# A change to a kernel

A Trainium2 kernel in Tile for eight cores. Each change is traced through the code before it is run; then its result is given, and at the end why.

## The inputs

From the reference program:

~~~python
D_MODEL = 1024
BATCH = 1
SEQ = 256
DEPTH = 2
D_FF = 2816
CHUNK = 128
A_GROUPS = 4
A_GROUP_CH = 128
A_HALF = A_GROUPS * A_GROUP_CH
N_HEADS = 8
HEAD_DIM = 64
ATT_W = N_HEADS * HEAD_DIM
IDX_HEADS = 8
IDX_DIM = 64
TOPK_MAX = 256
Q_BLOCK = 128
ROPE_THETA = 10000.0
EPS = 1e-6
SPLIT_SIZES = (A_HALF, A_HALF, ATT_W, ATT_W, ATT_W, IDX_HEADS * IDX_DIM, IDX_DIM, IDX_HEADS, D_MODEL, D_MODEL)
SPLIT_POINTS = tuple(int(v) for v in np.cumsum(SPLIT_SIZES)[:-1])
N_IN = int(sum(SPLIT_SIZES))
kernel_name = "hybrid_gmlp_dsa_macaron"
_drawn_inputs = setup_float32
def setup_float32(seed: int = 0) -> dict:
    key = jax.random.key(0)
    ks = jax.random.split(key, 20)
    f32 = jnp.float32
    def nrm(k, shape, scale):
        return jax.random.normal(k, shape, f32) * scale
    def gain(k, shape):
        return 1.0 + 0.05 * jax.random.normal(k, shape, f32)
    return {
        "x": jax.random.normal(ks[0], (BATCH, SEQ, D_MODEL), f32),
        "ffn1_norm": gain(ks[1], (DEPTH, D_MODEL)),
        "ffn1_w_gu": nrm(ks[2], (DEPTH, D_MODEL, 2 * D_FF), D_MODEL ** -0.5),
        "ffn1_w_down": nrm(ks[3], (DEPTH, D_FF, D_MODEL), D_FF ** -0.5),
        "mix_norm": gain(ks[4], (DEPTH, D_MODEL)),
        "w_in": nrm(ks[5], (DEPTH, D_MODEL, N_IN), D_MODEL ** -0.5),
        "b_gate": nrm(ks[6], (DEPTH, 2 * D_MODEL), 0.02),
        "gmlp_ln_g": gain(ks[7], (DEPTH, A_HALF)),
        "gmlp_ln_b": nrm(ks[8], (DEPTH, A_HALF), 0.02),
        "gmlp_w_s": nrm(ks[9], (DEPTH, A_GROUPS, CHUNK, CHUNK), 0.5 * CHUNK ** -0.5),
        "gmlp_b_s": 1.0 + 0.1 * jax.random.normal(ks[10], (DEPTH, A_GROUPS, CHUNK), f32),
        "w_pa": nrm(ks[11], (DEPTH, A_HALF, D_MODEL), A_HALF ** -0.5),
        "w_pb": nrm(ks[12], (DEPTH, ATT_W, D_MODEL), ATT_W ** -0.5),
        "w_out": nrm(ks[13], (DEPTH, D_MODEL, D_MODEL), D_MODEL ** -0.5),
        "ffn2_norm": gain(ks[14], (DEPTH, D_MODEL)),
        "ffn2_w_gu": nrm(ks[15], (DEPTH, D_MODEL, 2 * D_FF), D_MODEL ** -0.5),
        "ffn2_w_down": nrm(ks[16], (DEPTH, D_FF, D_MODEL), D_FF ** -0.5),
        "final_norm": gain(ks[17], (D_MODEL,)),
    }
def setup_float32(seed=0):
    import zlib
    import numpy as np
    out = dict(_drawn_inputs(seed))
    spreads = {}
    factors = {'b_gate': 8.0, 'gmlp_ln_g': 5.261, 'gmlp_ln_b': 8.0}
    for name, (base, spread) in spreads.items():
        noise = np.random.default_rng([zlib.crc32(name.encode()), seed]).standard_normal(out[name].shape)
        drawn = base * np.exp(spread * noise) if base else spread * noise
        out[name] = __import__('jax').numpy.asarray(drawn.astype(out[name].dtype))
    for name, factor in factors.items():
        out[name] = (out[name] * factor).astype(out[name].dtype)
    return out
def setup_inputs():
    return {k: jnp.asarray(v).astype(jnp.bfloat16) for k, v in setup_float32(0).items()}
~~~

## The kernel

This version passes the check below.

~~~python
from contextlib import ExitStack
import numpy as np
import ml_dtypes
from concourse import bass, mybir
BF = mybir.dt.bfloat16
F32 = mybir.dt.float32
AF = mybir.ActivationFunctionType
OP = mybir.AluOpType
AX = mybir.AxisListType
ALL = [list(range(8))]
C8 = ("core_a", "core_b", "hbm")
C4 = ("core_a", "core_b")
D, T, L, FF = 1024, 256, 2, 2816
FS = FF // 8
NEG = -1.0e30
SENT = -3.0e38
EPS = 1e-6
ATT = 64 ** -0.5
MT = [(0, 128), (128, 128), (256, 96)]
GC = 0.7978845608028654
GK = 0.044715
def input_shard_spec():
    return {
        "mix_norm": (None, C8),
        "ffn2_norm": (None, C8),
        "final_norm": (C8,),
        "ffn1_w_down": (None, C8, None),
        "ffn2_w_down": (None, C8, None),
        "gmlp_ln_g": (None, C8),
        "gmlp_ln_b": (None, C8),
        "gmlp_w_s": (None, C4, None, None),
        "gmlp_b_s": (None, C4, None),
        "w_pa": (None, None, C8),
        "w_pb": (None, None, C8),
        "w_out": (None, None, C8),
    }
def _tables():
    bf = ml_dtypes.bfloat16
    p = np.arange(128)
    t = np.arange(T, dtype=np.float64)
    inv = 10000.0 ** (-(2.0 * (p % 32)) / 64.0)
    ang = inv[:, None] * t[None, :]
    cos = np.cos(ang)
    sin = np.sin(ang) * np.where((p % 64) < 32, -1.0, 1.0)[:, None]
    ident = np.eye(128)
    sel = np.zeros((128, 2, 8))
    for g in range(2):
        sel[p, g, g * 4 + p // 32] = 1.0
    cf = np.concatenate([cos, sin, ident, sel.reshape(128, 16)], axis=1).astype(np.float32)
    perm = np.zeros((128, 128))
    swap = (p // 64) * 64 + ((p % 64) + 32) % 64
    perm[swap, p] = 1.0
    delta = (p[:, None] % 32 == np.arange(32)[None, :]).astype(np.float64)
    tril = np.tril(np.ones((128, 128)))
    rep = np.zeros((128, 128))
    rep[p % 32, p] = 1.0
    ones = np.tile(np.array([[1.0 / D, 4.0 / D]]), (128, 1))
    cb = np.concatenate([ident, perm, delta, ones, tril, rep], axis=1).astype(bf)
    s = np.arange(T)
    cz = np.zeros((8, 32, T), np.float32)
    for r in range(8):
        tok = np.concatenate([c * 128 + r * 16 + np.arange(16) for c in range(2)])
        cz[r] = np.where(s[None, :] <= tok[:, None], 0.0, NEG)
    return cf, cb, cz
def kernel(tc, ins, outs):
    nc = tc.nc
    PE, DVE, ACT, POOL, SP = nc.tensor, nc.vector, nc.scalar, nc.gpsimd, nc.sync
    cf_np, cb_np, cz_np = _tables()
    cf_d = nc.inline_tensor(cf_np, name="cf_tab")
    cb_d = nc.inline_tensor(cb_np, name="cb_tab")
    cz_d = nc.inline_tensor(cz_np, name="cz_tab")
    out = outs[0]
    pid_sp = SP.partition_id()
    pid_v = DVE.partition_id()
    ET = mybir.EngineType
    with ExitStack() as es:
        P = es.enter_context(tc.sbuf_pool(name="persist", bufs=1))
        WP = es.enter_context(tc.sbuf_pool(name="wts", bufs=2))
        W2 = es.enter_context(tc.sbuf_pool(name="work", bufs=2))
        PS = es.enter_context(tc.psum_pool(name="ps", bufs=2))
        es.enter_context(tc.manual_schedule(engines={ET.PE, ET.DVE, ET.Activation, ET.Pool, ET.SP}))
        def dep(inst, on):
            tc.add_manual_dep(inst.ins, on.ins.name, mybir.DependencyInfo(
                mybir.DependencyClass.Sync, mybir.DependencyReason.DATA), reason="pace")
        queue = []
        def enq(cost, o, i, **kw):
            queue.append((cost, o, i, kw))
        def pump(budget, after=None):
            while queue and budget > 0:
                c, o, i, kw = queue.pop(0)
                q = SP.dma_start(o, i, **kw)
                if after is not None:
                    dep(q, after)
                budget -= c
        wgu, wd, mw = {}, {}, [{} for _ in range(L)]
        def plan_gu(f, l, parts=(0, 1), step=2):
            if (f, l) not in wgu:
                wgu[f, l] = WP.tile([128, 8, 2, FS], BF, name="wgu")
            t = wgu[f, l]
            src = ins[f"ffn{f}_w_gu"][l].rearrange("(k p) (g c) -> p k g c", p=128, g=2)
            for q in parts:
                for kh in range(0, 8, step):
                    enq(.275 * step, t[:, kh:kh + step, q, :], src[:, kh:kh + step, q, bass.ds(pid_sp * FS, FS)])
        def plan_d(f, l):
            t = WP.tile([128, 3, D], BF, name="wd")
            wd[f, l] = t
            src = ins[f"ffn{f}_w_down"][l]
            for j, (o, m) in enumerate(MT):
                enq(0.75, t[0:m, j, :], src[o:o + m, :])
        def w1(l, nm, shape, dt=BF):
            t = WP.tile(shape, dt, name=nm, bufs=1)
            mw[l][nm] = t
            return t
        def plan_qk1(l):
            wi = ins["w_in"][l].rearrange("(k p) n -> p k n", p=128)
            t = w1(l, "qk1", [128, 8, 128])
            enq(.75, t[:, :, 0:64], wi[:, :, bass.ds(pid_sp * 64 + 2560, 64)])
            enq(.75, t[:, :, 64:128], wi[:, :, 3072:3136])
        def plan_mix1(l):
            wi = ins["w_in"][l].rearrange("(k p) n -> p k n", p=128)
            t = w1(l, "wi", [128, 8, 8])
            enq(.45, t[:], wi[:, :, 3136:3144])
            t = w1(l, "vvu", [128, 8, 192])
            enq(.75, t[:, :, 0:64], wi[:, :, bass.ds(pid_sp * 64 + 512, 64)])
            enq(.75, t[:, :, 64:128], wi[:, :, bass.ds(pid_sp * 64, 64)])
            enq(.75, t[:, :, 128:192], wi[:, :, bass.ds(pid_sp * 64 + 2048, 64)])
            t = w1(l, "qk2", [128, 8, 128])
            enq(.75, t[:, :, 0:64], wi[:, :, bass.ds(pid_sp * 64 + 1024, 64)])
            enq(.75, t[:, :, 64:128], wi[:, :, bass.ds(pid_sp * 64 + 1536, 64)])
        def plan_g(l):
            wi = ins["w_in"][l].rearrange("(k p) n -> p k n", p=128)
            t = w1(l, "g", [128, 8, 2, 128])
            for j in range(2):
                for k in range(0, 8, 4):
                    enq(.75, t[:, k:k + 4, j, :], wi[:, k:k + 4, bass.ds(pid_sp * 128 + 3144 + j * 1024, 128)])
        def plan_small(l):
            t = w1(l, "ws", [128, 128])
            enq(.2, t[:], ins["gmlp_w_s"][l, 0])
            t = w1(l, "bs", [128, 1])
            enq(.06, t[:], ins["gmlp_b_s"][l].rearrange("o p -> p o"), allow_slow_non_contiguous=True)
            t = w1(l, "lng", [128, 2, 64])
            enq(.1, t[:, 0, :], ins["gmlp_ln_g"][l:l + 1, :].broadcast_to([128, 64]))
            enq(.1, t[:, 1, :], ins["gmlp_ln_b"][l:l + 1, :].broadcast_to([128, 64]))
            t = w1(l, "bg", [128, 2])
            for j in range(2):
                enq(.06, t[:, j:j + 1], ins["b_gate"][l:l + 1, bass.ds(pid_sp * 128 + j * 1024, 128)].rearrange("o p -> p o"), allow_slow_non_contiguous=True)
        def plan_mix3(l):
            pa = w1(l, "pa", [64, 8, 128])
            pb = w1(l, "pb", [64, 8, 128])
            wo = w1(l, "wo", [128, 8, 128])
            enq(.75, pa[:], ins["w_pa"][l].rearrange("(r p) n -> p r n", p=64))
            enq(.75, pb[:], ins["w_pb"][l].rearrange("(r p) n -> p r n", p=64))
            wos = ins["w_out"][l].rearrange("(r p) n -> p r n", p=128)
            for k in range(0, 8, 4):
                enq(.75, wo[:, k:k + 4], wos[:, k:k + 4])
        xin = P.tile([128, 2, D], BF, name="xin")
        cb = P.tile([128, cb_np.shape[1]], BF, name="cb")
        identb, permb = cb[:, 0:128], cb[:, 128:256]
        delta32, onesb, trilb, repb = cb[:, 256:288], cb[:, 288:290], cb[:, 290:418], cb[:, 418:546]
        g0 = P.tile([8, 128], BF, name="g0")
        SP.dma_start(xin[:, 0, :], ins["x"][0, 0:128, :])
        SP.dma_start(cb[:, 0:128], cb_d[:, 0:128])
        SP.dma_start(g0[:], ins["ffn1_norm"][0].rearrange("(k p) -> k p", p=128))
        SP.dma_start(xin[:, 1, :], ins["x"][0, 128:256, :])
        plan_gu(1, 0)
        pump(99)
        plan_d(1, 0)
        pump(99)
        SP.dma_start(cb[:, 128:546], cb_d[:, 128:546])
        xown = P.tile([128, 2, 128], BF, name="xown")
        SP.dma_start(xown[:], ins["x"][0].rearrange("(c p) f -> p c f", p=128)[:, :, bass.ds(pid_sp * 128, 128)])
        gains = P.tile([128, 7], BF, name="gains")
        for j, nm in ((2, "mix_norm"), (4, "ffn2_norm")):
            SP.dma_start(gains[:, j:j + 2], ins[nm].rearrange("l p -> p l"), allow_slow_non_contiguous=True)
        SP.dma_start(gains[:, 1:2], ins["ffn1_norm"][1:2, bass.ds(pid_sp * 128, 128)].rearrange("l p -> p l"), allow_slow_non_contiguous=True)
        SP.dma_start(gains[:, 6:7], ins["final_norm"].rearrange("(p o) -> p o", o=1), allow_slow_non_contiguous=True)
        cf = P.tile([128, cf_np.shape[1]], F32, name="cf")
        cosT, sinT, identf = cf[:, 0:256], cf[:, 256:512], cf[:, 512:640]
        sel = cf[:, 640:656].rearrange("p (g h) -> p g h", g=2)
        cz = P.tile([32, T], F32, name="cz")
        plan_qk1(0)
        enq(1.0, cf[:], cf_d[:, :])
        enq(.2, cz[:], cz_d[bass.ds(pid_sp, 1), :, :].rearrange("o p s -> (o p) s"))
        pump(99)
        plan_mix1(0)
        warm_t = P.tile([128, 512], BF, name="warm")
        POOL.memset(warm_t[:], 0.0)
        mhalf = P.tile([128, 2], F32, name="mhalf")
        DVE.memset(mhalf[:], -0.5)
        hids = [P.tile([128, 384], BF, name=f"hid{h}") for h in range(2)]
        for t in hids:
            POOL.memset(t[:, FS:384], 0.0)
        gainf = P.tile([128, 7], F32, name="gainf")
        lnsc = P.tile([128, 4], F32, name="lnsc")
        for j in range(4):
            DVE.memset(lnsc[:, j:j + 1], (-1.0 if j % 2 == 0 else 1.0) / 512)
        gainh = P.tile([128, 7], F32, name="gainh")
        xT = P.tile([128, 2, 128], F32, name="xT")
        xTg = P.tile([128, 2, 128], F32, name="xTg")
        xgt = [P.tile([128, 8, 128], BF, name=f"xg{i}") for i in range(4)]
        NX = 6 * L
        ssg = [P.tile([128, 8, 1], F32, name=f"ssg{i}") for i in range(NX)]
        rst = [P.tile([128, 8, 128], BF, name=f"rs{i}") for i in range(4)]
        qx = P.tile([128, 8, 2, 16], BF, name="qx")
        qxa = P.tile([128, 8, 2, 16], BF, name="qxa")
        kag = P.tile([128, 8, T], BF, name="kag")
        vag = P.tile([128, 8, 128], BF, name="vag")
        lst = P.tile([128, 8, 4], F32, name="lst")
        uag = P.tile([64, 8, T], BF, name="uag")
        oag = [P.tile([64, 8, 4, 32], BF, name=f"oag{g}") for g in range(2)]
        zag = [P.tile([128, 8, 128], BF, name=f"zag{h}") for h in range(2)]
        shared = xgt + ssg + rst + [qx, qxa, kag, vag, lst, uag] + oag + zag
        nex = 2 * NX + 4 * L + L * 10
        cc = es.enter_context(tc.collective(
            replica_groups=ALL, sems=nex, shared_outs=[t[:] for t in shared]))
        sems = list(cc.sems)
        def bcast(dst, src, dst_tile, repeat=None, rearrange=None, sizes=None):
            s = sems.pop(0)
            inc = cc.remote_dma_broadcast_einops(dst, src, remote_sem=s, repeat=repeat, rearrange=rearrange, sizes=sizes)
            cc.wait_inc(s, inc, acquire=[dst_tile[:]])
        act = ACT.activation
        cnt = [0]
        def warm(n, cols=512, after=None):
            ps = PS.tile([128, 512], F32, name="w", bufs=1)
            for _ in range(n):
                i = PE.matmul(ps[:, 0:cols], warm_t[:, 0:128], warm_t[:, 0:cols], start=True, stop=True)
                if after is not None:
                    dep(i, after)
        def publish(h, ps, half, gi, final=False):
            o = Src()
            o.n = cnt[0]
            cnt[0] += 1
            o.x = xgt[o.n % 4]
            gs = gainh if half else gainf
            coef = 0.5 if half else 1.0
            o.x4 = 0 if gi in (2, 3, 6) else 1
            xb = W2.tile([128, 128], BF, name="xb", bufs=3)
            o.xb = DVE.scalar_tensor_tensor(xb[:], ps[:], gs[:, gi:gi + 1], xTg[:, h, :], OP.mult, OP.add)
            if final:
                pt = PS.tile([128, 128], BF, name="c")
                PE.transpose(pt[:], xb[:], identb)
            else:
                bcast(o.x[:], xb[:], o.x, repeat="R p f -> S p R f")
            DVE.scalar_tensor_tensor(xT[:, h, :], ps[:], coef, xT[:, h, :], OP.mult, OP.add)
            o.sq = W2.tile([128, 128], BF, name="sq")
            act(o.sq[:], xT[:, h, :], AF.Square)
            if final:
                xb = W2.tile([128, 128], BF, name="xbT", bufs=2)
                DVE.tensor_copy(xb[:], pt[:])
                bcast(o.x[:], xb[:], o.x, repeat="R p f -> S p R f")
            return o
        def publish2(o):
            p1 = PS.tile([128, 1], F32, name="c")
            PE.matmul(p1[:], o.sq[:], onesb[:, o.x4:o.x4 + 1], start=True, stop=True)
            ss = W2.tile([128, 1], F32, name="ss", bufs=3)
            DVE.tensor_scalar(ss[:], p1[:], (4.0 if o.x4 else 1.0) * EPS / 8, None, OP.add)
            n = o.n
            bcast(ssg[n][:], ss[:], ssg[n], repeat="R p f -> S p R f")
            def ssq():
                v = W2.tile([128, 1], F32, name="v", bufs=3)
                DVE.tensor_reduce(v[:], ssg[n][:, :, 0], AX.X, OP.add)
                return v
            o.ssq = ssq
        def regain(gnext):
            act(xTg[:], xT[:], AF.Copy, scale=gainf[:, gnext:gnext + 1])
        class Src:
            pass
        def rstd(o):
            v = o.ssq()
            r = W2.tile([128, 1], F32, name="r", bufs=4)
            POOL.tensor_tensor(r[:], v[:], mhalf[:, 0:1], OP.pow)
            return r
        def rbc(r, dst):
            ps = PS.tile([128, 128], F32, name="c")
            PE.matmul(ps[:], r[:].broadcast_to([128, 128]), identf, start=True, stop=True)
            act(dst, ps[:], AF.Copy)
        def ffn(f, l, S, gi, ri, final=False, pumps=(0, 0, 0, 0), first=None, pre_mix=lambda: None):
            wg, w_d = wgu[f, l], wd[f, l]
            st8 = [Src(), Src()]
            def dgr(h):
                o = st8[h]
                o.dg = W2.tile([128, 128], BF, name="dgr")
                DVE.tensor_scalar(o.dg[:], identb, o.r[:], o.r[:], OP.mult, OP.mult)
            def gmm(h):
                o = st8[h]
                o.pg = PS.tile([128, FS], F32, name="a")
                for k in range(8):
                    i = PE.matmul(o.pg[:], S[h].x[:, k, :], wg[:, k, 0, :], start=k == 0, stop=k == 7)
                    if k == 0:
                        first = i
                return first
            def umm(h):
                o = st8[h]
                o.pu = PS.tile([128, FS], F32, name="b", bufs=1)
                for k in range(8):
                    i = PE.matmul(o.pu[:], S[h].x[:, k, :], wg[:, k, 1, :], start=k == 0, stop=k == 7)
                return i
            def gate(h):
                o = st8[h]
                th = W2.tile([128, FS], BF, name="th")
                act(th[:], o.pg[:], AF.Tanh, scale=o.r[:])
                o.a = W2.tile([128, FS], F32, name="a")
                DVE.scalar_tensor_tensor(o.a[:], th[:], 1.0, o.pg[:], OP.add, OP.mult)
            def hid(h):
                o = st8[h]
                DVE.tensor_tensor(hids[h][:, 0:FS], o.pu[:], o.a[:], OP.mult)
            def tr(h, eng):
                o = st8[h]
                pt = PS.tile([128, 3, 128], F32, name="c")
                for j in range(3):
                    PE.matmul(pt[:, j, :], hids[h][:, j * 128:j * 128 + 128], o.dg[:], start=True, stop=True)
                o.hT = W2.tile([128, 3, 128], BF, name="hT")
                if eng is ACT:
                    act(o.hT[:], pt[:], AF.Copy)
                else:
                    DVE.tensor_copy(o.hT[:], pt[:])
            def down(h, q):
                o = st8[h]
                if q == 0:
                    o.st = W2.tile([128, 8, 128], BF, name="st")
                pd = PS.tile([128, 4, 128], F32, name="d")
                for ft in range(4):
                    fo = (q * 4 + ft) * 128
                    for j, (c0, m) in enumerate(MT):
                        i = PE.matmul(pd[:, ft, :], w_d[0:m, j, fo:fo + 128], o.hT[0:m, j, :], start=j == 0, stop=j == 2)
                if q == 0:
                    act(o.st[:, 0:4, :], pd[:], AF.Copy)
                else:
                    DVE.tensor_copy(o.st[:, 4:8, :], pd[:])
                    rr = rst[(ri * 2 + h) % 4]
                    bcast(rr[:], o.st[:], rr, rearrange="R p S f -> S p R f")
                return i
            def summ(h):
                rr = rst[(ri * 2 + h) % 4]
                ps = PS.tile([128, 128], F32, name="c")
                for k in range(8):
                    PE.matmul(ps[:], identb, rr[:, k, :], start=k == 0, stop=k == 7)
                return publish(h, ps, False, gi, final)
            st8[0].r = rstd(S[0])
            i = gmm(0)
            pump(pumps[0], i)
            if first:
                st8[1].r = rstd(S[1])
                gmm(1)
                gate(0)
                dgr(0)
                umm(0)
                hid(0)
                gate(1)
                dgr(1)
                umm(1)
                tr(0, ACT)
                first()
            else:
                umm(0)
                gate(0)
                dgr(0)
                st8[1].r = rstd(S[1])
                regain(gi)
                gmm(1)
                hid(0)
                tr(0, ACT)
                gate(1)
                umm(1)
                dgr(1)
            down(0, 0)
            hid(1)
            tr(1, DVE)
            i = down(0, 1)
            pump(pumps[1], i)
            down(1, 0)
            i = down(1, 1)
            pump(pumps[2], i)
            pre_mix()
            warm(4)
            o0 = summ(0)
            o1 = summ(1)
            publish2(o0)
            publish2(o1)
            warm(3)
            return [o0, o1]
        def swap_w(l):
            m = mw[l]
            m["qk1s"] = WP.tile([128, 8, 128], BF, name="qk1s", bufs=1)
            sw = m["qk1s"][:].rearrange("p k (b h c) -> p (k b) h c", b=2, h=2)
            so = m["qk1"][:].rearrange("p k (b h c) -> p (k b) h c", b=2, h=2)
            for q in range(2):
                DVE.tensor_copy(sw[:, :, q, :], so[:, :, 1 - q, :])
        def setup(l):
            m = mw[l]
            wm = W2.tile([128, 128], BF, name="wm")
            DVE.tensor_tensor(wm[:], m["ws"][:], trilb, OP.mult)
            pw = PS.tile([128, 128], BF, name="c")
            PE.transpose(pw[:], wm[:], identb)
            m["wsT"] = WP.tile([128, 128], BF, name="wsT", bufs=1)
            act(m["wsT"][:], pw[:], AF.Copy)
            m["bgf"] = WP.tile([128, 2], F32, name="bgf", bufs=1)
            DVE.tensor_scalar(m["bgf"][:], m["bg"][:], 0.5, None, OP.mult)
            m["bsf"] = WP.tile([128, 1], F32, name="bsf", bufs=1)
            DVE.tensor_scalar(m["bsf"][:], m["bs"][:], 0.5, None, OP.mult)
            m["lnf"] = WP.tile([128, 2, 64], F32, name="lnf", bufs=1)
            DVE.tensor_scalar(m["lnf"][:], m["lng"][:], 0.5, None, OP.mult)
        def mixer(l, S, gi, pumps):
            m = mw[l]
            R1 = W2.tile([128, 2, 128], BF, name="R1", bufs=1)
            QK = W2.tile([128, 2, 128], BF, name="QK", bufs=1)
            rb = W2.tile([128, 2, 128], F32, name="rb", bufs=1)
            hown = W2.tile([128, 8, 4, 2, 16], BF, name="hown", bufs=1)
            vt = W2.tile([128, 2, 64], BF, name="vt", bufs=1)
            ls = W2.tile([128, 2, 2], F32, name="ls", bufs=1)
            yy = W2.tile([128, 2, 128], F32, name="yy", bufs=1)
            r, xs_, x2_, y_ = [None] * 2, [None] * 2, [None] * 2, [None] * 2
            first_mm = [None]
            def qkmm(w, h, tag="a"):
                pa = PS.tile([128, 128], F32, name=tag, bufs=1 if tag == "b" else 2)
                for k in range(8):
                    i = PE.matmul(pa[:], w[:, k, :], S[h].x[:, k, :], start=k == 0, stop=k == 7)
                    if k == 0:
                        first_mm[0] = i
                return pa
            def cs(tab, h):
                return tab[:, h * 128:h * 128 + 128]
            def index_q(h):
                pa = qkmm(m["qk1"], h)
                i0 = first_mm[0]
                pb = qkmm(m["qk1s"], h, "b")
                t1 = W2.tile([128, 128], F32, name="t1")
                t2 = W2.tile([128, 128], F32, name="t2")
                DVE.tensor_tensor(t1[:], pa[:], cs(cosT, h), OP.mult)
                DVE.tensor_tensor(t2[:], pb[:], cs(sinT, h), OP.mult)
                DVE.tensor_tensor(R1[0:64, h, :], t1[0:64], t2[0:64], OP.add)
                return (t1, t2), i0
            def index_k(h, t):
                t1, t2 = t
                DVE.tensor_tensor(t1[64:128], t1[64:128], t2[64:128], OP.add)
                DVE.tensor_tensor(R1[64:128, h, :], t1[64:128], rb[64:128, h, :], OP.mult)
            def vvu(h):
                pv = PS.tile([128, 192], F32, name="d")
                for k in range(8):
                    PE.matmul(pv[:], S[h].x[:, k, :], m["vvu"][:, k, :], start=k == 0, stop=k == 7)
                return pv
            def vvu_ev(h, pv):
                xs_[h] = W2.tile([128, 128], F32, name="gx")
                act(xs_[h][:], pv[:, 0:128], AF.Copy, scale=r[h][:])
                x2_[h] = W2.tile([128, 128], F32, name="gx2")
                act(x2_[h][:], pv[:, 0:128], AF.Square, scale=r[h][:])
                act(vt[:, h, :], pv[:, 128:192], AF.Copy, scale=r[h][:])
            def gelu1(h):
                x, x2 = xs_[h], x2_[h]
                DVE.scalar_tensor_tensor(x2[:], x2[:], 1.0 / GK, x[:], OP.add, OP.mult)
                y_[h] = W2.tile([128, 128], F32, name="gth")
                act(y_[h][:], x2[:], AF.Tanh, scale=GC * GK)
            def gelu2(h):
                th = y_[h]
                y_[h] = yy[:, h, :]
                DVE.scalar_tensor_tensor(yy[:, h, :], th[:], 1.0, xs_[h][:], OP.add, OP.mult)
                jk = W2.tile([128, 64], F32, name="jk2")
                act(jk[:], yy[:, h, 0:64], AF.Copy, accum_out=ls[:, h, 0:1])
                act(jk[:], yy[:, h, 0:64], AF.Square, accum_out=ls[:, h, 1:2])
            def own(h):
                DVE.tensor_copy(hown[:, :, :, h, :], S[h].x[:, :, bass.ds(pid_v * 16, 16)].unsqueeze(2).broadcast_to([128, 8, 4, 16]))
            def qk_evict(h, pa):
                xf = W2.tile([128, 128], F32, name="xf")
                act(xf[:], pa[:], AF.Copy)
                xs = W2.tile([128, 128], BF, name="xs")
                act(xs[:], pa[:], AF.Copy)
                return xf, xs
            def qk_perm(xs):
                pb = PS.tile([128, 128], F32, name="b", bufs=1)
                PE.matmul(pb[:], permb, xs[:], start=True, stop=True)
                pf = W2.tile([128, 128], F32, name="pf")
                act(pf[:], pb[:], AF.Copy)
                return pf
            def qk_fin(h, xf, pf):
                POOL.tensor_tensor(xf[:], xf[:], cs(cosT, h), OP.mult)
                POOL.tensor_tensor(pf[:], pf[:], cs(sinT, h), OP.mult)
                POOL.tensor_tensor(xf[:], xf[:], pf[:], OP.add)
                POOL.tensor_tensor(QK[:, h, :], xf[:], rb[:, h, :], OP.mult)
            r[0] = rstd(S[0])
            ta, i = index_q(0)
            pump(pumps[0], i)
            rbc(r[0], rb[:, 0, :])
            r[1] = rstd(S[1])
            index_k(0, ta)
            tb, _ = index_q(1)
            bcast(qx[64:128], R1[0:64].rearrange("p c (s q) -> p c s q", s=8), qx, rearrange="R p c S q -> S p R c q")
            rbc(r[1], rb[:, 1, :])
            pvA = vvu(0)
            own(0)
            own(1)
            index_k(1, tb)
            vvu_ev(0, pvA)
            pvB = vvu(1)
            pwi = PS.tile([128, 8], F32, name="c")
            for k in range(8):
                PE.matmul(pwi[:], hown[:, k].rearrange("p g c q -> p (g c q)"), m["wi"][:, k, :], start=k == 0, stop=k == 7)
            Wg = W2.tile([128, 2, 32], BF, name="Wg", bufs=1)
            wcol = W2.tile([128, 2], F32, name="wcol", bufs=1)
            for g in range(2):
                jk = W2.tile([128, 8], F32, name="jk")
                DVE.scalar_tensor_tensor(jk[:], pwi[:], 1.0, sel[:, g, :], OP.mult, OP.mult, accum_out=wcol[:, g:g + 1])
            for g in range(2):
                DVE.tensor_scalar(Wg[:, g, :], delta32, wcol[:, g:g + 1], None, OP.mult)
            gelu1(0)
            kif = R1[64:128].rearrange("p c t -> p (c t)")
            qf = qx[64:128].rearrange("p r c q -> p (r c q)")
            rl = W2.tile([128, 2, T], BF, name="rl", bufs=1)
            psc = []
            for g in range(2):
                p_ = PS.tile([128, T], F32, name="a")
                PE.matmul(p_[:], qf[:, g * 128:g * 128 + 128], kif, start=True, stop=True)
                psc.append(p_)
            act(rl[:, 0, :], psc[0][:], AF.Relu)
            DVE.tensor_scalar(rl[:, 1, :], psc[1][:], 0.0, None, OP.max)
            vvu_ev(1, pvB)
            paA = qkmm(m["qk2"], 0, "d")
            gelu1(1)
            pss = PS.tile([32, T], F32, name="c")
            for g in range(2):
                PE.matmul(pss[:], Wg[:, g, :], rl[:, g, :], start=g == 0, stop=g == 1)
            work = W2.tile([32, T], F32, name="wk", bufs=1)
            DVE.tensor_tensor(work[:], pss[:], cz[:], OP.add)
            paB = qkmm(m["qk2"], 1, "d")
            xfA, xsA = qk_evict(0, paA)
            pfA = qk_perm(xsA)
            xfB, xsB = qk_evict(1, paB)
            pfB = qk_perm(xsB)
            qk_fin(0, xfA, pfA)
            gelu2(0)
            gelu2(1)
            bcast(lst[:], ls[:].rearrange("p h c -> p (h c)"), lst, repeat="R p f -> S p R f")
            qk_fin(1, xfB, pfB)
            bcast(qxa[64:128], QK[0:64].rearrange("p c (s q) -> p c s q", s=8), qxa, rearrange="R p c S q -> S p R c q")
            bcast(kag[64:128], QK[64:128].rearrange("p c t -> p (c t)"), kag, repeat="R p f -> S p R f")
            bcast(vag[:], vt[:].rearrange("p c d -> p (c d)"), vag, repeat="R p f -> S p R f")
            tg = []
            def gates(j):
                p_ = PS.tile([128, 2, 128], F32, name="a")
                for h in range(2):
                    for k in range(8):
                        PE.matmul(p_[:, h, :], m["g"][:, k, j, :], S[h].x[:, k, :], start=k == 0, stop=k == 7)
                gs = W2.tile([128, 2, 128], F32, name="gs")
                act(gs[:], p_[:], AF.Copy)
                th = W2.tile([128, 2, 128], F32, name=f"tg{j}", bufs=1)
                tg.append((gs, th))
            def gates_fin():
                for j in range(2):
                    gs, th = tg[j]
                    POOL.tensor_tensor(gs[:], gs[:], rb[:], OP.mult)
            st4 = W2.tile([128, 4], F32, name="st4")
            st42 = st4[:].rearrange("p (h c) -> p h c", h=2)
            m2 = W2.tile([128, 2], F32, name="m2")
            lr = W2.tile([128, 2], F32, name="lr")
            nb = W2.tile([128, 2], F32, name="nb")
            uT = W2.tile([64, 2, 128], BF, name="uT", bufs=1)
            vf = W2.tile([128, 2, 64], F32, name="vf", bufs=1)
            vn = W2.tile([128, 2, 64], BF, name="vn", bufs=1)
            def ln_rs():
                POOL.tensor_tensor(lr[:], m2[:], mhalf[:], OP.pow)
                POOL.tensor_tensor(nb[:], st42[:, :, 0], lr[:], OP.mult)
                for h in range(2):
                    act(vf[:, h, :], yy[:, h, 0:64], AF.Identity, scale=lr[:, h:h + 1], bias=nb[:, h:h + 1])
                    POOL.tensor_tensor(vf[:, h, :], vf[:, h, :], m["lnf"][:, 0, :], OP.mult)
                    POOL.tensor_tensor(vn[:, h, :], vf[:, h, :], m["lnf"][:, 1, :], OP.add)
            def mix(h):
                pm = PS.tile([128, 64], F32, name="a")
                PE.matmul(pm[:], m["wsT"][:], vn[:, h, :], start=True, stop=True)
                ub = W2.tile([128, 64], BF, name="ub")
                DVE.scalar_tensor_tensor(ub[:], pm[:], m["bsf"][:], yy[:, h, 64:128], OP.add, OP.mult)
                pu = PS.tile([64, 128], BF, name="c")
                PE.transpose(pu[:], ub[:], identb)
                act(uT[:, h, :], pu[:], AF.Copy)
            def uag_send():
                bcast(uag[:], uT[:].rearrange("p h t -> p (h t)"), uag, repeat="R p f -> S p R f")
            psA = [None, None]
            def heads(g):
                psA[g] = PS.tile([128, T], F32, name="d")
                for j in range(4):
                    h8 = g * 4 + j
                    PE.matmul(psA[g][j * 32:j * 32 + 32, :], qxa[64:128, h8].rearrange("p c q -> p (c q)"), kag[64:128, h8, :],
                              start=True, stop=False, skip_group_check=True)
            fill = {
                0: [lambda: gates(0)],
                1: [lambda: gates(1)],
                3: [lambda: heads(0)],
                4: [lambda: heads(1)],
                6: [lambda: DVE.tensor_reduce(st4[:], lst[:].rearrange("p r c -> p c r"), AX.X, OP.add)],
                7: [lambda: DVE.tensor_tensor(st4[:], st4[:], lnsc[:], OP.mult)],
                8: [lambda: DVE.tensor_tensor(m2[:], st42[:, :, 0], st42[:, :, 0], OP.mult)],
                9: [lambda: DVE.tensor_tensor(m2[:], st42[:, :, 1], m2[:], OP.subtract)],
                10: [lambda: DVE.tensor_scalar(m2[:], m2[:], 0.0, 4 * EPS, OP.max, OP.add), ln_rs],
                11: [lambda: regain(gi)],
                14: [lambda: mix(0)],
                15: [lambda: mix(1), uag_send, gates_fin],
            }
            step = 0
            for it in range(8):
                m8 = W2.tile([32, 8], F32, name="m8")
                i = DVE.max(m8[:], work[:])
                pump(pumps[1], i)
                for f_ in fill.get(step, ()):
                    f_()
                step += 1
                i = DVE.match_replace(work[:], m8[:], work[:], SENT)
                if 4 <= it <= 6:
                    warm(2, after=i)
                for f_ in fill.get(step, ()):
                    f_()
                step += 1
            for g in range(2):
                PE.matmul(psA[g][:], repb[0:32], czb[:], start=False, stop=False, skip_group_check=True)
            mkb = W2.tile([32, T], BF, name="mkb", bufs=1)
            i = DVE.tensor_scalar(mkb[:], work[:], -2.0e38, NEG, OP.is_gt, OP.mult)
            for g in range(2):
                PE.matmul(psA[g][:], repb[0:32], mkb[:], start=False, stop=True, skip_group_check=True)
            for j in range(2):
                act(tg[j][1][:], tg[j][0][:], AF.Tanh, scale=0.5, bias=m["bgf"][:, j:j + 1])
            prs = []
            for g in range(2):
                mx = W2.tile([128, 1], F32, name="mx")
                DVE.tensor_reduce(mx[:], psA[g][:], AX.X, OP.max)
                nm = W2.tile([128, 1], F32, name="nm")
                DVE.tensor_scalar(nm[:], mx[:], -ATT, None, OP.mult)
                pr = W2.tile([128, T], BF, name="pr")
                sme = W2.tile([128, 1], F32, name="sme")
                act(pr[:], psA[g][:], AF.Exp, scale=ATT, bias=nm[:], accum_out=sme[:])
                prs.append((pr, sme))
            dgs = []
            for g in range(2):
                rc = W2.tile([128, 1], F32, name="rc")
                DVE.reciprocal(rc[:], prs[g][1][:])
                dg = W2.tile([128, 128], BF, name="dg")
                i = DVE.tensor_scalar(dg[:], identb, rc[:], None, OP.mult)
                dgs.append(dg)
                if g == 0:
                    pump(pumps[2], i)
            pTs = []
            for g in range(2):
                pt = PS.tile([128, 2, 128], F32, name="a")
                for j in range(2):
                    PE.matmul(pt[:, j, :], prs[g][0][:, j * 128:j * 128 + 128], dgs[g][:], start=True, stop=True)
                pT = W2.tile([128, 2, 128], BF, name="pT")
                if g == 0:
                    act(pT[:], pt[:], AF.Copy)
                else:
                    DVE.tensor_copy(pT[:], pt[:])
                pTs.append(pT)
            for g in range(2):
                po = PS.tile([64, 4, 32], F32, name="d")
                for j in range(4):
                    for kb in range(2):
                        PE.matmul(po[:, j, :], vag[:, g * 4 + j, kb * 64:kb * 64 + 64], pTs[g][:, kb, j * 32:j * 32 + 32], start=kb == 0, stop=kb == 1)
                ob = W2.tile([64, 4, 32], BF, name="ob")
                if g == 0:
                    act(ob[:], po[:], AF.Copy)
                else:
                    i = DVE.tensor_copy(ob[:], po[:])
                bcast(oag[g][:].rearrange("p r h q -> p r (h q)"), ob[:].rearrange("p h q -> p (h q)"), oag[g], repeat="R p f -> S p R f")
            pump(pumps[3], i)
            zas = []
            for h in range(2):
                py = PS.tile([128, 128], F32, name="c")
                for k in range(8):
                    PE.matmul(py[:], m["pa"][:, k, :], uag[:, k, h * 128:h * 128 + 128], start=k == 0, stop=k == 7)
                za = W2.tile([128, 128], F32, name="za")
                DVE.scalar_tensor_tensor(za[:], tg[0][1][:, h, :], 1.0, py[:], OP.add, OP.mult)
                zas.append(za)
            for h in range(2):
                py = PS.tile([128, 8, 16], F32, name="a")
                for k in range(8):
                    PE.matmul(py[:], m["pb"][:, k, :], oag[k // 4][:, :, k % 4, h * 16:h * 16 + 16], start=k == 0, stop=k == 7)
                zb = W2.tile([128, 128], F32, name="zb")
                DVE.scalar_tensor_tensor(zb[:], tg[1][1][:, h, :], 1.0, py[:].rearrange("p r q -> p (r q)"), OP.add, OP.mult)
                z = W2.tile([128, 128], BF, name="z")
                DVE.tensor_tensor(z[:], zb[:], zas[h][:], OP.add)
                bcast(zag[h][:], z[:], zag[h], repeat="R p f -> S p R f")
            warm(3)
            res = []
            for h in range(2):
                po = PS.tile([128, 128], F32, name="a")
                for k in range(8):
                    PE.matmul(po[:], m["wo"][:, k, :], zag[h][:, k, :], start=k == 0, stop=k == 7)
                res.append(publish(h, po, True, gi))
            for o in res:
                publish2(o)
            return res
        warm(4)
        pgm = PS.tile([128, 8], BF, name="c")
        PE.transpose(pgm[:], g0[:], identb[0:8, 0:8])
        g0f = P.tile([128, 8], F32, name="g0f")
        DVE.tensor_copy(g0f[:], pgm[:])
        S0 = []
        for h in range(2):
            o = Src()
            xt = xgt[2 + h]
            o.x = xt
            ss0 = P.tile([128, 1], F32, name=f"ss0_{h}")
            S0.append((o, xt, ss0))
        def load_x(h):
            o, xt, ss0 = S0[h]
            for q in range(2):
                pt = PS.tile([128, 4, 128], BF, name="d")
                for j in range(4):
                    k = q * 4 + j
                    PE.transpose(pt[:, j, :], xin[:, h, k * 128:k * 128 + 128], identb)
                DVE.tensor_tensor(xt[:, q * 4:q * 4 + 4, :], pt[:], g0f[:, q * 4:q * 4 + 4].unsqueeze(2).broadcast_to([128, 4, 128]), OP.mult)
            jk = W2.tile([128, D], BF, name="jkx", bufs=1)
            act(jk[:], xin[:, h, :], AF.Square, scale=2.0 * D ** -0.5, accum_out=ss0[:])
            DVE.tensor_scalar(ss0[:], ss0[:], 4 * EPS, None, OP.add)
            o.ssq = lambda: ss0
        load_x(0)
        czb = P.tile([32, T], BF, name="czb")
        started = []
        load_x(1)
        def own_x():
            DVE.tensor_copy(gainf[:, 1:7], gains[:, 1:7])
            DVE.tensor_scalar(gainh[:, 1:7], gainf[:, 1:7], 0.5, None, OP.mult)
            for h in range(2):
                pt = PS.tile([128, 128], BF, name="c")
                PE.transpose(pt[:], xown[:, h, :], identb)
                act(xT[:, h, :], pt[:], AF.Copy)
            regain(2)
            DVE.tensor_copy(czb[:], cz[:])
        S = [s[0] for s in S0]
        plan_small(0)
        plan_g(0)
        for l in range(L):
            last = l == L - 1
            g2 = 6 if last else 1
            S = ffn(1, l, S, 2 + l, 2 * l, pumps=((4.2, .6, .1), (6.4, .6, .1))[l],
                    first=own_x if l == 0 else None, pre_mix=lambda: (swap_w(l), setup(l)))
            plan_mix3(l)
            if l == 0:
                plan_gu(2, l)
                plan_d(2, l)
                plan_gu(1, l + 1)
            S = mixer(l, S, 4 + l, (1.4, .75, .7, 1.0))
            if not last:
                plan_d(1, l + 1)
                plan_qk1(l + 1)
                plan_mix1(l + 1)
                plan_small(l + 1)
                plan_g(l + 1)
            S = ffn(2, l, S, g2, 2 * l + 1, final=last, pumps=(6.4, .6, .1))
            if not last:
                plan_gu(2, l + 1)
                plan_d(2, l + 1)
        for h in range(2):
            rr = rstd(S[h])
            ot = W2.tile([128, D], BF, name="ot", bufs=2)
            DVE.tensor_scalar(ot[:], S[h].x[:].rearrange("p r f -> p (r f)"), rr[:], None, OP.mult)
            SP.dma_start(out[0, h * 128:h * 128 + 128, :], ot[:])
~~~

## The check

Each version is built for the chip and then run in the instruction-level simulator with its race detector on. The run must end, and the outputs must be finite and agree with the reference within bounds. A version can fail by a data race, a semaphore race, a deadlock, NaN or inf, wrong values, a read of memory that it has not written, or a refusal by the build. The simulator fills memory that was never written with NaN and refuses most reads of bytes that still belong to an earlier tile. Tile gives a tile its slot at its first write; tiles of one tag take their slots in the order in which the code first writes them, while other ready work may be reordered; a deadlock over slots is found when the kernel is built.

## Change 1, to the kernel above

~~~diff
--- before.py
+++ after.py
@@ -338,6 +338,8 @@
                 return publish(h, ps, False, gi, final)
             st8[0].r = rstd(S[0])
             i = gmm(0)
+            if not first:
+                publish2(S[1])
             pump(pumps[0], i)
             if first:
                 st8[1].r = rstd(S[1])
@@ -371,13 +373,11 @@
             down(1, 0)
             i = down(1, 1)
             pump(pumps[2], i)
-            pre_mix()
-            warm(4)
+            warm(2)
             o0 = summ(0)
             o1 = summ(1)
             publish2(o0)
-            publish2(o1)
-            warm(3)
+            pre_mix()
             return [o0, o1]
         def swap_w(l):
             m = mw[l]
@@ -478,7 +478,9 @@
                 POOL.tensor_tensor(QK[:, h, :], xf[:], rb[:, h, :], OP.mult)
             r[0] = rstd(S[0])
             ta, i = index_q(0)
+            publish2(S[1])
             pump(pumps[0], i)
+            own(0)
             rbc(r[0], rb[:, 0, :])
             r[1] = rstd(S[1])
             index_k(0, ta)
@@ -486,11 +488,9 @@
             bcast(qx[64:128], R1[0:64].rearrange("p c (s q) -> p c s q", s=8), qx, rearrange="R p c S q -> S p R c q")
             rbc(r[1], rb[:, 1, :])
             pvA = vvu(0)
-            own(0)
             own(1)
             index_k(1, tb)
             vvu_ev(0, pvA)
-            pvB = vvu(1)
             pwi = PS.tile([128, 8], F32, name="c")
             for k in range(8):
                 PE.matmul(pwi[:], hown[:, k].rearrange("p g c q -> p (g c q)"), m["wi"][:, k, :], start=k == 0, stop=k == 7)
@@ -499,9 +499,8 @@
             for g in range(2):
                 jk = W2.tile([128, 8], F32, name="jk")
                 DVE.scalar_tensor_tensor(jk[:], pwi[:], 1.0, sel[:, g, :], OP.mult, OP.mult, accum_out=wcol[:, g:g + 1])
-            for g in range(2):
-                DVE.tensor_scalar(Wg[:, g, :], delta32, wcol[:, g:g + 1], None, OP.mult)
-            gelu1(0)
+            DVE.tensor_scalar(Wg[:, 0, :], delta32, wcol[:, 0:1], None, OP.mult)
+            pvB = vvu(1)
             kif = R1[64:128].rearrange("p c t -> p (c t)")
             qf = qx[64:128].rearrange("p r c q -> p (r c q)")
             rl = W2.tile([128, 2, T], BF, name="rl", bufs=1)
@@ -511,10 +510,11 @@
                 PE.matmul(p_[:], qf[:, g * 128:g * 128 + 128], kif, start=True, stop=True)
                 psc.append(p_)
             act(rl[:, 0, :], psc[0][:], AF.Relu)
+            act(Wg[:, 1, :], delta32, AF.Copy, scale=wcol[:, 1:2])
             DVE.tensor_scalar(rl[:, 1, :], psc[1][:], 0.0, None, OP.max)
+            gelu1(0)
             vvu_ev(1, pvB)
             paA = qkmm(m["qk2"], 0, "d")
-            gelu1(1)
             pss = PS.tile([32, T], F32, name="c")
             for g in range(2):
                 PE.matmul(pss[:], Wg[:, g, :], rl[:, g, :], start=g == 0, stop=g == 1)
@@ -526,13 +526,17 @@
             xfB, xsB = qk_evict(1, paB)
             pfB = qk_perm(xsB)
             qk_fin(0, xfA, pfA)
-            gelu2(0)
-            gelu2(1)
-            bcast(lst[:], ls[:].rearrange("p h c -> p (h c)"), lst, repeat="R p f -> S p R f")
-            qk_fin(1, xfB, pfB)
-            bcast(qxa[64:128], QK[0:64].rearrange("p c (s q) -> p c s q", s=8), qxa, rearrange="R p c S q -> S p R c q")
-            bcast(kag[64:128], QK[64:128].rearrange("p c t -> p (c t)"), kag, repeat="R p f -> S p R f")
-            bcast(vag[:], vt[:].rearrange("p c d -> p (c d)"), vag, repeat="R p f -> S p R f")
+            fill0 = [lambda: gelu1(1), lambda: (gelu2(0), gelu2(1))]
+            late = []
+            def qk_send():
+                qk_fin(1, xfB, pfB)
+                for f_ in late:
+                    f_()
+            def stat_send():
+                bcast(lst[:], ls[:].rearrange("p h c -> p (h c)"), lst, repeat="R p f -> S p R f")
+            late.append(lambda: bcast(qxa[64:128], QK[0:64].rearrange("p c (s q) -> p c s q", s=8), qxa, rearrange="R p c S q -> S p R c q"))
+            late.append(lambda: bcast(kag[64:128], QK[64:128].rearrange("p c t -> p (c t)"), kag, repeat="R p f -> S p R f"))
+            late.append(lambda: bcast(vag[:], vt[:].rearrange("p c d -> p (c d)"), vag, repeat="R p f -> S p R f"))
             tg = []
             def gates(j):
                 p_ = PS.tile([128, 2, 128], F32, name="a")
@@ -560,8 +564,8 @@
                 POOL.tensor_tensor(nb[:], st42[:, :, 0], lr[:], OP.mult)
                 for h in range(2):
                     act(vf[:, h, :], yy[:, h, 0:64], AF.Identity, scale=lr[:, h:h + 1], bias=nb[:, h:h + 1])
-                    POOL.tensor_tensor(vf[:, h, :], vf[:, h, :], m["lnf"][:, 0, :], OP.mult)
-                    POOL.tensor_tensor(vn[:, h, :], vf[:, h, :], m["lnf"][:, 1, :], OP.add)
+                POOL.tensor_tensor(vf[:], vf[:], m["lnf"][:, 0:1, :].broadcast_to([128, 2, 64]), OP.mult)
+                POOL.tensor_tensor(vn[:], vf[:], m["lnf"][:, 1:2, :].broadcast_to([128, 2, 64]), OP.add)
             def mix(h):
                 pm = PS.tile([128, 64], F32, name="a")
                 PE.matmul(pm[:], m["wsT"][:], vn[:, h, :], start=True, stop=True)
@@ -572,6 +576,9 @@
                 act(uT[:, h, :], pu[:], AF.Copy)
             def uag_send():
                 bcast(uag[:], uT[:].rearrange("p h t -> p (h t)"), uag, repeat="R p f -> S p R f")
+            def causal():
+                for g in range(2):
+                    PE.matmul(psA[g][:], repb[0:32], czb[:], start=False, stop=False, skip_group_check=True)
             psA = [None, None]
             def heads(g):
                 psA[g] = PS.tile([128, T], F32, name="d")
@@ -580,18 +587,16 @@
                     PE.matmul(psA[g][j * 32:j * 32 + 32, :], qxa[64:128, h8].rearrange("p c q -> p (c q)"), kag[64:128, h8, :],
                               start=True, stop=False, skip_group_check=True)
             fill = {
-                0: [lambda: gates(0)],
-                1: [lambda: gates(1)],
+                0: [fill0[0], lambda: gates(0)],
+                1: [fill0[1], stat_send, qk_send, lambda: gates(1)],
                 3: [lambda: heads(0)],
-                4: [lambda: heads(1)],
+                4: [lambda: heads(1), causal],
                 6: [lambda: DVE.tensor_reduce(st4[:], lst[:].rearrange("p r c -> p c r"), AX.X, OP.add)],
                 7: [lambda: DVE.tensor_tensor(st4[:], st4[:], lnsc[:], OP.mult)],
                 8: [lambda: DVE.tensor_tensor(m2[:], st42[:, :, 0], st42[:, :, 0], OP.mult)],
                 9: [lambda: DVE.tensor_tensor(m2[:], st42[:, :, 1], m2[:], OP.subtract)],
                 10: [lambda: DVE.tensor_scalar(m2[:], m2[:], 0.0, 4 * EPS, OP.max, OP.add), ln_rs],
                 11: [lambda: regain(gi)],
-                14: [lambda: mix(0)],
-                15: [lambda: mix(1), uag_send, gates_fin],
             }
             step = 0
             for it in range(8):
@@ -602,19 +607,20 @@
                     f_()
                 step += 1
                 i = DVE.match_replace(work[:], m8[:], work[:], SENT)
-                if 4 <= it <= 6:
+                if 3 <= it <= 6:
                     warm(2, after=i)
                 for f_ in fill.get(step, ()):
                     f_()
                 step += 1
-            for g in range(2):
-                PE.matmul(psA[g][:], repb[0:32], czb[:], start=False, stop=False, skip_group_check=True)
             mkb = W2.tile([32, T], BF, name="mkb", bufs=1)
             i = DVE.tensor_scalar(mkb[:], work[:], -2.0e38, NEG, OP.is_gt, OP.mult)
             for g in range(2):
                 PE.matmul(psA[g][:], repb[0:32], mkb[:], start=False, stop=True, skip_group_check=True)
-            for j in range(2):
-                act(tg[j][1][:], tg[j][0][:], AF.Tanh, scale=0.5, bias=m["bgf"][:, j:j + 1])
+            mix(0)
+            mix(1)
+            uag_send()
+            gates_fin()
+            warm(2)
             prs = []
             for g in range(2):
                 mx = W2.tile([128, 1], F32, name="mx")
@@ -653,6 +659,8 @@
                 ob = W2.tile([64, 4, 32], BF, name="ob")
                 if g == 0:
                     act(ob[:], po[:], AF.Copy)
+                    for j in range(2):
+                        act(tg[j][1][:], tg[j][0][:], AF.Tanh, scale=0.5, bias=m["bgf"][:, j:j + 1])
                 else:
                     i = DVE.tensor_copy(ob[:], po[:])
                 bcast(oag[g][:].rearrange("p r h q -> p r (h q)"), ob[:].rearrange("p h q -> p (h q)"), oag[g], repeat="R p f -> S p R f")
@@ -681,8 +689,7 @@
                 for k in range(8):
                     PE.matmul(po[:], m["wo"][:, k, :], zag[h][:, k, :], start=k == 0, stop=k == 7)
                 res.append(publish(h, po, True, gi))
-            for o in res:
-                publish2(o)
+            publish2(res[0])
             return res
         warm(4)
         pgm = PS.tile([128, 8], BF, name="c")
@@ -727,7 +734,7 @@
         for l in range(L):
             last = l == L - 1
             g2 = 6 if last else 1
-            S = ffn(1, l, S, 2 + l, 2 * l, pumps=((4.2, .6, .1), (6.4, .6, .1))[l],
+            S = ffn(1, l, S, 2 + l, 2 * l, pumps=((4.2, 0, .1), (5.6, 0, .1))[l],
                     first=own_x if l == 0 else None, pre_mix=lambda: (swap_w(l), setup(l)))
             plan_mix3(l)
             if l == 0:
@@ -741,10 +748,11 @@
                 plan_mix1(l + 1)
                 plan_small(l + 1)
                 plan_g(l + 1)
-            S = ffn(2, l, S, g2, 2 * l + 1, final=last, pumps=(6.4, .6, .1))
+            S = ffn(2, l, S, g2, 2 * l + 1, final=last, pumps=(6, 0, .1))
             if not last:
                 plan_gu(2, l + 1)
                 plan_d(2, l + 1)
+        publish2(S[1])
         for h in range(2):
             rr = rstd(S[h])
             ot = W2.tile([128, D], BF, name="ot", bufs=2)
~~~

### Trace

1. Hunks in order.
- `ffn` start: `publish2(S[1])` after `gmm(0)` when `first` is None (PSUM tag "c", `ss`, one `ssg`, one semaphore).
- `ffn` end: `pre_mix()` moves behind `publish2(o0)`; `publish2(o1)` leaves; warm counts change.
- `mixer` start: `publish2(S[1])` added; `own(0)` moves up.
- `vvu(1)` moves below the `wcol` reductions; `Wg[:, 1]` moves to ACT; `gelu1(0)` moves.
- `gelu1(1)`, `gelu2`, the `lst` send, `qk_fin(1)` and three broadcasts go into fill steps 0 and 1.
- `ln_rs`: the two POOL multiplies and adds are merged over h with a broadcast of `lnf`.
- `causal()` at step 4; `mix`, `uag_send` and `gates_fin` go after the mask matmuls; the gate Tanh goes to the first `ob`.
- `mixer` end: only `publish2(res[0])`. After the layer loop: `publish2(S[1])`.
- Pumps: `(4.2, 0, .1)`, `(5.6, 0, .1)` and `(6, 0, .1)` instead of `(4.2, .6, .1)`, `(6.4, .6, .1)` and `(6.4, .6, .1)`.

2. Is every deferred `publish2` made once, before its `rstd`? The first `ffn` gets `S0`, whose `ssq` is set in `load_x`, and skips the call. Each later consumer calls `publish2(S[1])` before `rstd(S[1])`: mixer before `r[1] = rstd(S[1])`, `ffn` before the else branch's `st8[1].r = rstd(S[1])`, and the tail before its loop. There are 2 publishes × 3 phases × 2 layers = 12, which equals `NX = 6 * L`. The count of semaphores used is unchanged.

3. Does `o1.sq` survive? Tag "sq" takes W2's two slots; `o0.sq` and `o1.sq` fill them. The next first write to "sq" is in the following phase's `publish`, long after the deferred matmul reads `o1.sq`. Closed. `p1` takes one of two "c" banks and is released by the DVE `tensor_scalar`.

4. Can the moved `own(0)` read early? It reads `S[0].x`, which `index_q(0)` has already consumed, and writes a single `hown` tile. Its reader, the `pwi` matmul, still follows `own(1)`. Closed.

5. `Wg[:, 1]` on ACT: in and out are SBUF, and `scale=wcol[:, 1:2]` is a [128,1] per-partition operand, which the Trainium skill (ScalarE: Activation LUTs) allows. `wcol` column 1 is written by the preceding `accum_out`. `Wg` is read only at `pss`. Legal.

6. Fill order: step 0 runs `gelu1(1)`; its `xs_[1]` and `x2_[1]` come from `vvu_ev(1, pvB)` earlier. Step 1 runs `gelu2(0)`, `gelu2(1)`, then `stat_send` after both `ls` halves are written. `qk_send` finishes `QK[:, 1]` before the `qxa` and `kag` broadcasts. `heads(0)` is at step 3 and the `lst` reduction at step 6. All producers precede their readers.

7. `causal` at step 4 follows `heads(1)`, and `heads(0)` ran at step 3. `czb` was written in `own_x`. The start matmuls cover all four quadrants j = 0..3 of each psA bank, so the `start=False` add lands on set bits. Later "d" tiles are the two `po`, written after the softmax reads of psA. Closed.

8. `ln_rs`: `lnf` [128,1,64] broadcast over h matches `vf` [128,2,64]; all operands are SBUF, as POOL needs. `mix` runs after `vn`. `gates_fin` precedes the Tanh, which precedes the `za` read of `tg[0][1]`. Closed.

9. Now the pumps. Who writes the tiles that `setup(0)` reads? After the last `pump(99)` the queue holds `plan_mix1(0)`: .45 for `wi`, three .75 for `vvu`, two .75 for `qk2`, total 4.2. Then `plan_small(0)` adds `ws` .2, `bs` .06, `lng` .1 and .1, `bg` .06 and .06. Then `plan_g(0)` adds four of .75.

10. First `ffn`, layer 0, with pumps (4.2, 0, .1). `pump(4.2)`: 4.2 − .45 leaves 3.75, and five times .75 leaves 0. In doubles, 4.2 − .45 rounds to exactly 3.75, so the loop stops with `ws` at the head of the queue. `pump(0)`: `while queue and budget > 0` fails at once. `pump(.1)`: pops `ws`, the budget becomes −.1, and it stops. Left unissued: `bs`, both `lng` rows, both `bg` columns, all of `g`.

Under the old `.6`, the whole small group (.58) went out at pump 1 and its remaining .02 popped one `g` piece.

11. Does anything issue them before the read? Between `pump(pumps[2], i)` and the read stand `warm(2)`, `summ(0)`, `summ(1)`, `publish2(o0)`; none pumps. Then `pre_mix()` runs `setup(0)`: `ws` is written, so `wm` and `wsT` are fine. Next is `DVE.tensor_scalar(m["bgf"][:], m["bg"][:], 0.5, ...)`. The only writers of `m["bg"]` are the two `enq(.06, t[:, j:j + 1], ...)` entries, still queued. `m["bs"]` and `m["lng"]` are equally unwritten. The next pump is `pump(pumps[0], i)` in the mixer, after `setup` in the code. The moved `pre_mix` does not reach that far.

Those tiles are "wts" tiles with `bufs=1` and no earlier writer, so at layer 0 the read has no producer at all. The later DMA would be ordered only after the read.

12. A second hole of the same kind. In mixer 0, `pump(1.4)` pops the five small entries (.38), leaving 1.02, then `g` pieces (j0,k0) and (j0,k4). At iteration 0 `pump(.75)` pops (j1,k0). Step 0 runs `gates(0)`, whose pieces are issued. Step 1, same iteration, runs `gates(1)`, which reads `m["g"][:, 4:8, 1, :]`; that piece is popped only by iteration 1's pump. So that read, too, precedes its first write.

13. Later trips, briefly. Iterations 1 to 7 issue the last `g` piece, `pa`, `pb`, two `wo`, then `gu(2,0)` at .55, two per pump; the .7 and 1.0 pumps finish `gu(2,0)`. `ffn(2,0)`'s `pump(6)` sends `d(2,0)` before `down`, and seven pieces of `gu(1,1)`. Nothing here precedes the fault in step 11.

14. Weighing. The reordering of publishes, fills and causal adds closes. The pump budget does not: with `pumps[1] = 0`, the small parameters of layer 0 are not loaded when `setup(0)` reads them, on every schedule, since a DMA not yet emitted cannot be ordered ahead. Of the reads without a producer, `bg` in `setup(0)` is met first, and `g` in `gates(1)` comes later. The forecast is a read of memory never written, reported either at build or by the simulator; a NaN reaching an output would be only its consequence.

Verdict before the run: it reads memory that it has not written, or goes out of bounds (chance of passing: 3 in 100).

### Result

The version read memory that it had not written, or went out of bounds.

~~~text
concourse.bass_interp.WorkerFailure: Worker process crashed during simulation: 2 (exit code 1), 4 (exit code 1), 5 (exit code 1), 6 (exit code 1), 7 (exit code 1)
Worker 2 raised RuntimeError: Attempt to read data for sbuf tensor bg_245 (id: 67) accessed memory that's uninitialized
(The other workers' errors are in this exception's `raised`, and on stderr.)
~~~

## Trying a fix

Step 11 found this fault. The message's sbuf tensor `bg_245` is `m["bg"]`, read in `setup(0)` while both .06 entries are still queued behind the middle pump of 0. Raising layer 0's first pump to 4.8 covers 4.2 plus .58, keeps the middle pump at 0, and also cures step 12's `g` piece.

~~~diff
--- before.py
+++ after.py
@@ -735,5 +735,5 @@
             last = l == L - 1
             g2 = 6 if last else 1
-            S = ffn(1, l, S, 2 + l, 2 * l, pumps=((4.2, 0, .1), (5.6, 0, .1))[l],
+            S = ffn(1, l, S, 2 + l, 2 * l, pumps=((4.8, 0, .1), (5.6, 0, .1))[l],
                     first=own_x if l == 0 else None, pre_mix=lambda: (swap_w(l), setup(l)))
             plan_mix3(l)
~~~

The 4.8 pump leaves .02 after the small group and pops one `g` piece; .1 pops the second and mixer 0's 1.4 the last two, before `gates`. `ffn(2, 0)` then sends `gu(1,1)`, `d(1,1)` and one `qk1` piece. In layer 1, 5.6 covers 4.95 plus .58, leaving .07. No space or semaphore count changes. The remaining risk is an ordering fault in the reordered publishes or fills that the crash hid; the recount favours a pass. Chance of passing: 88 in 100.

The patched version passed the check.

The run confirms that a first pump of 4.8 issues the small loads of layer 0 before `setup(0)` and that no further fault that the check finds is left in the patched version; the patched version was not run on a chip. The patch cures the fault. It raises layer 0's first budget above the 4.2 of both earlier versions, so that the three pumps again add up to 4.9 as in the kernel before the change, and the middle pump stays at 0. Restoring `.6` there would issue the same pieces, one pump later (not run).

## Why change 1 failed

The rule is the check's: no read of memory that was not written. In layer 0 of the kernel before the change, the `.6` pump sent the whole small group before `pre_mix()`. Nothing else protected these reads, because a DMA issued after a read cannot be ordered ahead of it. The code settles the chip: `bgf`, `bsf` and `lnf` would be computed from stale SBUF bytes. A chip would be harmed (not run).

The trace in hindsight. The forecast was right, and steps 9 to 11 decided it. Step 12's second fault, `gates(1)` before the last `g` piece, recounts correctly but was never run alone; the patched version lacks it, since all four pieces are issued before iteration 0. The trace does not follow `setup(1)`. In the failing version the 5.6 pump there starts with `d(1,1)`, and 5.6 and .1 end before `qk2` and the small group, so the same shortage recurs. In the patched version `d(1,1)` and one `qk1` piece are already sent, and 5.6 covers the small group.

To carry over. When a change alters the budgets of a paced load queue or moves a reader of its tiles, replay the pops in order for every layer and check that each load is issued before the first read of the bytes it writes, since a load emitted later cannot be ordered ahead of that read.
